# A change to a kernel

A Trainium2 kernel in raw Bass. Each change is traced through the code before it is run; then its result is given, and at the end why.

## The inputs

From the reference program:

~~~python
D_MODEL = 2048
BATCH = 1
SEQ = 256
DEPTH = 2
CHUNK = 64
N_MIXERS = 2
N_A = (DEPTH + N_MIXERS - 1) // N_MIXERS
N_B = DEPTH // N_MIXERS
NORM_EPS = 1e-6
SGU_BLOCK = 128
SGU_WIDTH = 2 * D_MODEL
SGU_GROUPS = 16
SGU_GROUP_DIM = SGU_WIDTH // SGU_GROUPS
MLA_HEADS = 16
Q_LORA_RANK = 448
KV_LORA_RANK = 512
QK_NOPE_DIM = 128
QK_ROPE_DIM = 64
V_HEAD_DIM = 128
MLA_WIDTH = MLA_HEADS * V_HEAD_DIM
ROPE_THETA = 10000.0
Q_BLOCK = 128
N_MIXERS_2 = 3
HEAD_DIM = 64
ROPE_DIM = HEAD_DIM // 4
ROPE_THETA_2 = 500000.0
NORM_EPS_2 = 1e-5
A_HEADS = D_MODEL // HEAD_DIM
A_KV_HEADS = A_HEADS // 8
A_GROUP = A_HEADS // A_KV_HEADS
A_WIDTH = A_HEADS * HEAD_DIM
A_KV_WIDTH = A_KV_HEADS * HEAD_DIM
A_IN = 2 * A_WIDTH + 2 * A_KV_WIDTH
A_WINDOW = 128
A_QBLOCK = 128
B_HEADS = D_MODEL // HEAD_DIM
B_KV_GROUPS = 4
B_GROUP = B_HEADS // B_KV_GROUPS
B_WIDTH = B_HEADS * HEAD_DIM
B_KV_WIDTH = B_KV_GROUPS * HEAD_DIM
B_N_BRANCH = 3
CMP_BLOCK = 32
CMP_STRIDE = 16
SLC_BLOCK = 64
def setup_inputs(seed=0):
    out = dict(first_inputs(seed))
    for name, value in second_inputs(seed + 1).items():
        if name != "x":
            out[name + "_2"] = value
    return out
def setup_inputs(seed=0):
    import zlib
    import numpy as np
    out = dict(_drawn_inputs(seed))
    spreads = {}
    factors = {'ada_b': 2.928,
     'sgu_norm_g': 5.804,
     'sgu_b_s': 4.799,
     'mla_q_norm_g': 8.0,
     'mla_kv_norm_g': 3.65,
     'norm_w_2': 8.0,
     'final_norm_w_2': 7.806,
     'a_sinks_2': 4.903,
     'b_cmp_k_pos_2': 8.0,
     'b_cmp_v_pos_2': 16.032}
    for name, (base, spread) in spreads.items():
        noise = np.random.default_rng([zlib.crc32(name.encode()), seed]).standard_normal(out[name].shape)
        drawn = base * np.exp(spread * noise) if base else spread * noise
        out[name] = __import__('jax').numpy.asarray(drawn.astype(out[name].dtype))
    for name, factor in factors.items():
        out[name] = (out[name] * factor).astype(out[name].dtype)
    return out
~~~

## The kernel

This version passes the check below. Parts that the changes do not touch are left out, as marked.

~~~python
from contextlib import ExitStack
import numpy as np
import concourse.bass as bass
from concourse import mybir
from concourse.alu_op_type import AluOpType as ALU
F32 = mybir.dt.float32
F32R = mybir.dt.float32r
I32 = mybir.dt.int32
ACT = mybir.ActivationFunctionType
AX = mybir.AxisListType.X
ds = bass.ds
P = 128
S = 256
TB = S // P
D = 2048
KT = D // P
NB = 512
CHUNK_KT = 4
SPLIT_KT = 2
RING = 4
SCPB = KT // SPLIT_KT
LEAD = RING - 1
# ... lines 23 to 41 left out
ADA_C = 512
ADA_N = D // ADA_C
# ... lines 44 to 84 left out
def build(nc, T, stages=STAGES):
    es = ExitStack()
    with es:
# ... lines 88 to 169 left out
        rope_t = [take(TB * HPP * 32) for _ in range(4)]
        krT = take(S)
        q_sb = [take(TB * HPP * QKD).rearrange("p (t n) -> p t n", t=TB) for _ in range(2)]
# ... lines 173 to 177 left out
        prob = [take(SCW) for _ in range(HPP)]
        probT = [take(SCW) for _ in range(HPP)]
# ... lines 180 to 226 left out
        sums2 = [sm(TB * HG) for _ in range(3)]
# ... lines 228 to 242 left out
        proj_free = sem("proj_free")
        ada_full = [sem(f"ada_full{j}") for j in range(4)]
        ada_used = sem("ada_used")
        acc_zero = sem("acc_zero")
        acc_init = sem("acc_init")
        cols_done = sem("cols_done")
        aff_ready = sem("aff_ready")
        gate_rows = sem("gate_rows")
        gate_read = sem("gate_read")
# ... lines 252 to 263 left out
        v_norm = sem("v_norm")
# ... lines 265 to 272 left out
        yT_done = sem("yT_done")
# ... lines 274 to 348 left out
        chunk_base, block_base, chunks_per, split_base, whole_base = {}, {}, {}, {}, {}
        c_at = b_at = s_at = 0
        for name, blocks, chunks, split in (
                ("sgu_v", 8, SCPB, 1), ("sgu_uz", 16, SCPB, 1), ("sgu_out", 4, 2 * SCPB, 1),
# ... lines 353 to 356 left out
            chunk_base[name], block_base[name], chunks_per[name], split_base[name] = c_at, b_at, chunks, s_at
# ... lines 358 to 363 left out
        def x_final(idx, b):
            if idx <= 2:
                return x_blk, 4 * (idx - 1) + b + 1
            return proj_free, block_base[("a_out", "b_out")[idx - 3]] + b + 1
        more_after = {"sgu_out": stages >= 2, "mla_out": stages >= 3, "a_out": stages >= 4}
# ... lines 369 to 376 left out
        CREDIT = {"ptc_act": 1, "ptc_dve": 1, "ogc_done": 1, "og_done": 1, "ada_used": ADA_N, "pt_done": 2, "pv_done": 1,
# ... lines 378 to 382 left out
        def group_splits(places, m, g, split_chunk, last, tail_too):
            def split_at(where):
                if last or (where == "tail" and not tail_too):
                    return
                for i in places[m.branches].get(where, ()):
                    split_chunk(f"{m.name}_q", SCPB * (g + 1), 2 + LEAD + i)
# ... lines 389 to 391 left out
        def _(sp):
# ... lines 393 to 401 left out
            def raw_chunk(name, c, src, slot, first=False):
                if not first:
# ... lines 404 to 406 left out
            def stream(name, n0, n1, w, col0, cpb=SCPB, width=NB):
# ... lines 408 to 412 left out
                else:
                    with sp.Fori(n0, n1) as i:
                        body(i)
            w_in = T["sgu_w_in"][0]
            for j in range(RING):
                raw_chunk("sgu_v", j, w_in[j * 256:(j + 1) * 256, SGU_W:SGU_W + NB], j, first=True)
            def ada0_tile(t, us, first=False):
                for u in us:
                    for m in range(2):
                        q = 2 * u + m
                        if not first:
# ... lines 424 to 426 left out
            ada0_tile(0, range(2), first=True)
            with sp.Fori(1, KT // 2) as t:
# ... lines 429 to 434 left out
            def uz_block(n):
# ... lines 436 to 439 left out
                for part in range(2):
# ... lines 441 to 445 left out
                    for j in range(SCPB):
                        raw_chunk("sgu_uz", 2 * SCPB * n + part * SCPB + j,
                                  w_in[j * 256:(j + 1) * 256, ds(part * 2 * SGU_W + n * NB, NB)], j % RING)
            uz_block(0)
            with sp.Fori(1, 8) as n:
                uz_block(n)
            stream("sgu_out", 0, 4, T["sgu_w_out"][0], 0, cpb=2 * SCPB)
            if stages >= 2:
                stream("mla_in", 0, 6, T["mla_w_in"][0], 0)
                with sp.Fori(0, 4) as i:
# ... lines 456 to 479 left out
                sp.dma_start(w2v, T["b_cmp_v_w2_2"][0].rearrange("(k p) n -> p k n", p=P)).then_inc(w2_in, 16)
                stream("b_q", 0, 4, w, 0)
                stream("b_out", 0, 4, T["b_w_out_2"][0], 0)
            if stages < 5:
                sp.wait_ge(*x_final(stages, 3))
            for tb in range(TB):
                if stages == 5:
                    sp.wait_ge(out_ready, tb + 1)
                sp.dma_start(T["out"][0][tb * P:(tb + 1) * P, :], (x_sb if stages < 5 else y_sb)[:, tb, :]
                             ).then_inc(out_in, 16)
            sp.wait_ge(out_in, 16 * TB)
        ADA_STAGES = ((0, 2 * D, 1), (1, 0, 0), (1, D, 1), (1, 2 * D, 0))
        @block.gpsimd
        def _(pool):
            pool.memset(ones[:, :], 1.0).then_inc(ones_set, 1)
            def ada_chunks(stage, t):
                layer, col, _ = ADA_STAGES[stage]
                T_ = t + KT * stage
                for j in range(ADA_N):
                    if not (isinstance(T_, int) and T_ == 0):
                        pool.wait_ge(ada_used, ADA_N * T_ + (j + 1))
                    pool.dma_start(ada_buf[:, j, :],
                                   T["ada_w"][layer][ds(t * P, P), col + j * ADA_C:col + (j + 1) * ADA_C]
                                   ).then_inc(ada_full[j], 16)
            zeroed = [0]
            def init_acc(half, layer, col):
                acc = ada_acc[:, half * D:(half + 1) * D]
                pool.memset(acc, 0.0).then_inc(acc_zero, 1)
                zeroed[0] += 1
                pool.wait_ge(acc_zero, zeroed[0])
                pool.dma_start(acc[0:1, :], T["ada_b"][layer:layer + 1, col:col + D]).then_inc(acc_init, 16)
            init_acc(0, 0, 0)
            init_acc(1, 0, D)
            pool.dma_start(gate_g[:, :], T["post_g"][0:1, :].to_broadcast([P, D])).then_inc(postg_in, 16)
            ada_chunks(0, 0)
            for stage, (layer, col, half) in enumerate(ADA_STAGES):
                if stage < 2:
                    pool.wait_ge(cols_done, 1)
                elif stage == 2:
                    pool.wait_ge(gate_rows, 4)
                else:
                    pool.wait_ge(cols_done, 2)
                init_acc(half, layer, col)
                with pool.Fori(0 if stage else 1, KT) as t:
                    ada_chunks(stage, t)
            pool.wait_ge(w_used, block_done("sgu_uz", 15))
            pool.dma_start(x_sgu, T["x"][0].rearrange("(t p) n -> p t n", p=P)).then_inc(x_back, 16)
            if stages >= 2:
                pool.wait_ge(proj_free, block_base["sgu_out"] + 4)
                pool.dma_start(gate_g[:, :], T["post_g"][1:2, :].to_broadcast([P, D])).then_inc(postg_in, 16)
            if stages >= 4:
                for j in range(RING):
                    pool.wait_ge(w1_used, j + 1)
                    pool.dma_start(w1_ring[:, j], T["b_cmp_v_w1_2"][0][j * 512:(j + 1) * 512, :]
                                   .rearrange("(k p) n -> p k n", p=P)).then_inc(w1_full[1][j], 16)
            if stages >= 5:
                pool.wait_ge(w_used, block_done("b_q", NKV - 1))
                pool.dma_start(last_gain, T["final_norm_w_2"].rearrange("(a n) -> a n", a=1).to_broadcast([P, D])
                               ).then_inc(gain_in, 16)
        N_NORMS = min(stages + 1, 5)
        @block.tensor
        def _(pe):
            pe.wait_ge(consts_in, 32)
            pe.wait_ge(ones_set, 1)
            def gemm_k(k, hi, lo, bank, name, c, n_k=KT, width=NB, norm=None):
                j = k // SPLIT_KT
                if k % SPLIT_KT == 0:
                    pe.wait_ge(lo_done, c + (split_base[name] + j + 1))
                    if norm is not None:
                        pe.wait_ge(xT_free[j % 2], norm * KT // 4 + j // 2 + 1)
                w_hi, w_lo = (split_ring[:, j % RING, e, k % SPLIT_KT, 0:width] for e in range(2))
                for tb in range(TB):
                    out = ps[:, bank + tb, 0:width]
                    pe.matmul(out, hi(k, tb), w_hi, start=(k == 0), stop=False)
                    pe.matmul(out, hi(k, tb), w_lo, start=False, stop=False)
                    mm = pe.matmul(out, lo(k, tb), w_hi, start=False, stop=(k == n_k - 1))
                if k % SPLIT_KT == SPLIT_KT - 1:
                    mm.then_inc(w_used, 1)
                    if norm is not None and j + 2 < KT // 2:
                        norm_transpose(norm, j + 2)
            def gemm_split(hi, lo, bank, name, c, n_k=KT, width=NB, norm=None):
                for k in range(n_k):
                    gemm_k(k, hi, lo, bank, name, c, n_k, width, norm)
# ... lines 563 to 565 left out
            yT_parts = (parts((yT_hi, yT_hi))[0],
# ... lines 567 to 581 left out
            def ada_columns(n_cols, acc_lo, at):
                for f in range(n_cols):
                    mm = pe.matmul(ps[:, 4, at + f:at + f + 1], ada_acc[:, acc_lo + f * P:acc_lo + (f + 1) * P],
                                   ones[:, 0:1], start=True, stop=True)
                return mm
# ... lines 587 to 591 left out
            ada_columns(2 * KT, 0, 0).then_inc(cols_done, 1)
            norm_start(0)
            def v_blocks(i, first=False):
                for u in range(2):
                    if not first:
                        pe.wait_ge(proj_free, 2 * i + u - 1)
                    gemm_split(*hT_parts, 2 * u, "sgu_v", 2 * SCPB * i + SCPB * u, norm=0 if first and not u else None)
            v_blocks(0, first=True)
            with pe.Fori(1, 4) as i:
                v_blocks(i)
            pe.wait_ge(ada_used, CREDIT["ada_used"] + ADA_N * KT)
            for bank in range(2):
                pe.wait_ge(xT_free[bank], KT // 4)
            gate_row_sums(D)
            def mix(n):
                pe.wait_ge(wcur_done, n + 1)
                for tb in range(TB):
                    for g in range(GPB):
                        mm = pe.matmul(ps[:, 4 + tb, g * SGU_GD:(g + 1) * SGU_GD], w_cur[:, g, :],
                                       v_sb[:, tb, ds(n * NB + g * SGU_GD, SGU_GD)], start=True, stop=True)
                mm.then_inc(mix_done, 1)
            def y_transposes(n):
                pe.wait_ge(y_done, n + 1)
                if not (isinstance(n, int) and n == 0):
                    pe.wait_ge(yT_done, n)
                for tb in range(TB):
                    for k in range(NB // P):
                        mm = pe.transpose(ps[:, 6 + tb, k * P:(k + 1) * P], y_t[:, tb, k * P:(k + 1) * P], ident)
                mm.then_inc(yt_done, 1)
            def uz(n, first=False):
                b0 = block_base["sgu_uz"]
                if not first:
                    pe.wait_ge(proj_free, b0 + 2 * n - 1)
# ... lines 625 to 649 stand in the diff
                        if not first:
                            pe.wait_ge(proj_free, block_base[name] + 2 * i + u - 1)
                        gemm_split(*hT_parts, 2 * u, name, 2 * SCPB * i + SCPB * u, norm=1 if first and not u else None)
                norm_start(1)
                pe.wait_ge(proj_free, block_base["mla_in"])
                in_blocks("mla_in", 0, first=True)
                with pe.Fori(1, 3) as i:
                    in_blocks("mla_in", i)
                pe.wait_ge(ada_used, CREDIT["ada_used"] + 4 * KT * ADA_N)
                pe.wait_ge(aff_ready, 2)
                for bank in range(2):
                    pe.wait_ge(xT_free[bank], 2 * KT // 4)
                gate_row_sums(0)
                pe.wait_ge(c_normed, 1)
                pe.wait_ge(proj_free, block_base["mla_heads"])
                pe.wait_ge(gate_read, 8)
                for k in range(4):
                    for tb in range(TB):
                        at = (k % 2) * S + tb * P
                        pe.transpose(ps[0:QL_P, 6 + k // 2, at:at + P], craw[:, tb, k * QL_P:(k + 1) * QL_P], ident)
                        pe.transpose(ps[:, 4 + k // 2, at:at + P],
                                     craw[:, tb, QL + k * P:QL + (k + 1) * P], ident)
                for tb in range(TB):
                    mm = pe.transpose(ps[0:ROPE, 2, tb * P:(tb + 1) * P], craw[:, tb, QL + KVL:QL + KVL + ROPE], ident)
                mm.then_inc(cT_turned, 1)
                pe.wait_ge(cT_act, 1)
                pe.wait_ge(cT_dve, 1)
                c0, b0 = chunk_base["mla_heads"], block_base["mla_heads"]
                def q_gemm(pair, par):
                    for k in range(4):
                        gemm_k4(k, cqT, 0, pair, 2 * par, HPP * QKD, QL_P)
# ... lines 681 to 694 left out
                def heads(i, par, last=False):
# ... lines 696 to 698 left out
                    pe.wait_ge(ptc_act, CREDIT["ptc_act"] + p)
                    pe.wait_ge(ptc_dve, CREDIT["ptc_dve"] + p)
# ... lines 701 to 711 left out
                    pe.wait_ge(ogc_done, CREDIT["ogc_done"] + p)
# ... lines 713 to 720 left out
                    pe.wait_ge(og_done, CREDIT["og_done"] + p)
# ... lines 722 to 733 left out
                        pe.wait_ge(exp_done, 2 * p + h + 1)
                        for b in range(3):
                            mm = pe.transpose(ps[:, 6 + h, b * P:(b + 1) * P], prob[h][:, b * P:(b + 1) * P], ident)
                        mm.then_inc(pt_done, 1)
                    if not last:
                        kv_gemm(nxt, nxt[1], (0, 1))
                    pe.wait_ge(ptc_act, CREDIT["ptc_act"] + p + 1)
                    pe.wait_ge(ptc_dve, CREDIT["ptc_dve"] + p + 1)
                    for h in range(HPP):
                        v = lambda tb: kv_sb[par][:, tb, h * S + NOPE:(h + 1) * S]
                        at = h * S
                        pe.matmul(ps[:, 4, at:at + P], probT[h][:, 0:P], v(0), start=True, stop=True)
                        pe.matmul(ps[:, 4, at + P:at + 2 * P], probT[h][:, P:2 * P], v(0), start=True, stop=False)
                        mm = pe.matmul(ps[:, 4, at + P:at + 2 * P], probT[h][:, 2 * P:3 * P], v(1),
                                       start=False, stop=True)
                    mm.then_inc(pv_done, 1)
                    if not last:
                        kv_gemm(nxt, nxt[1], (2, 3))
                    pe.wait_ge(og_done, CREDIT["og_done"] + p + 1)
                    for h in range(HPP):
                        for tb in range(TB):
                            at = h * S + tb * P
                            mm = pe.transpose(ps[:, 5, at:at + P], og[:, tb, h * VH:(h + 1) * VH], ident)
                    mm.then_inc(ogt_done, 1)
                q_gemm((0, 0), 0)
                kv_gemm((0, 0), 0)
                with pe.Fori(0, 3) as i:
                    for par in range(2):
                        heads(i, par)
                heads(3, 0)
                heads(3, 1, last=True)
# ... lines 765 to 774 stand in the diff
            def kvz(m):
                name = m.name
                if m.branches == 1:
                    gemm_split(*hT_parts, 0, "a_kvz", 0, norm=2)
                    z_name, z_at = "a_kvz", 1
                else:
                    b0 = block_base["b_kv"]
                    for b in range(4):
                        if b >= 2:
                            pe.wait_ge(proj_free, b0 + b - 1)
                        gemm_split(*hT_parts, 2 * (b % 2), "b_kv", SCPB * b, width=NB if b < 3 else 96,
                                   norm=None if b else 3)
                    z_name, z_at = "b_z", 0
                b0 = block_base[z_name] + z_at
                def z_blocks(i, us=range(2)):
                    for u in us:
                        b = 2 * i + u
                        pe.wait_ge(proj_free, b0 + b - 1)
                        gemm_split(*hT_parts, 2 * ((z_at + u) % 2), z_name, SCPB * (b + z_at))
                z_blocks(0)
                for br in range(m.branches):
                    pe.wait_ge(m.kdup, br + 1)
                    if br:
                        pe.wait_ge(m.kT_act, br)
                        pe.wait_ge(m.kT_dve, br)
                    for g in range(NKV):
                        for tb in range(TB):
                            at = (g % 2) * S + tb * P
                            mm = pe.transpose(ps[:, 4 + g // 2, at:at + P], k_dup[br][:, tb, g * P:(g + 1) * P], ident)
                    mm.then_inc(m.k_turned, 1)
                if m.branches == 2:
                    for c in range(2):
# ... lines 807 to 843 left out
            def groups(m):
                name, NU = m.name + "_q", m.units
                b0 = block_base[name]
# ... lines 847 to 882 left out
                def first_queries(g):
                    pe.wait_ge(proj_free, b0 + g)
                    for k in range(tail):
                        gemm_k(k, *hT_parts, 0, name, SCPB * g)
                def group(g, last=False, tail_too=True):
                    k_next = [tail]
                    def next_queries(where):
                        for _ in range(0 if last else fill.get(where, 0)):
                            gemm_k(k_next[0], *hT_parts, 0, name, SCPB * (g + 1))
# ... lines 892 to 951 left out
                for k in range(KT):
                    gemm_k(k, *hT_parts, 0, name, 0)
# ... lines 954 to 960 left out
                with pe.Fori(0, NKV - 2) as g:
# ... lines 962 to 965 left out
            for m, idx in ((ma, 2), (mb, 3)):
                if m is not None:
                    norm_start(idx)
                    pe.wait_ge(proj_free, block_base["a_kvz" if idx == 2 else "b_kv"])
# ... lines 970 to 975 left out
        def _(act):
# ... lines 977 to 997 left out
            def split_chunk(name, c, j):
                g, slot = chunk_base[name], j % RING
                act.wait_ge(raw_full[slot], filled_at(split_base[name], c, j))
                if not (isinstance(c, int) and g + c + j < RING):
                    act.wait_ge(w_used, c + (g + j - RING + 1))
                act.activation(split_ring[:, slot, 0], raw_ring[:, slot], ACT.Copy).then_inc(hi_done, 1)
            def splits(name, c, n=SCPB, more=True, start=LEAD):
                for j in range(start, LEAD + n if more else n):
                    split_chunk(name, c, j)
            def hT_copies(idx, name):
                if idx < 2:
                    act.wait_ge(aff_ready, idx + 1)
                for kp in range(KT // 2):
# ... lines 1011 to 1020 left out
                    if kp >= 2:
                        split_chunk(name, 0, kp + 1)
# ... lines 1023 to 1025 left out
            for j in range(LEAD):
                split_chunk("sgu_v", 0, j)
            hT_copies(0, "sgu_v")
            def v_blocks(i, first=False):
                for u in range(2):
                    splits("sgu_v", 2 * SCPB * i + SCPB * u, start=HT_NEXT if first and not u else LEAD)
# ... lines 1032 to 1034 left out
            v_blocks(0, first=True)
            with act.Fori(1, 4) as i:
# ... lines 1037 to 1044 left out
            def uz(n, first=False):
                b0 = block_base["sgu_uz"]
                splits("sgu_uz", 2 * SCPB * n)
                if not first:
                    act.wait_ge(y_done, n)
                act.wait_ge(w_used, block_done("sgu_uz", 2 * n))
                act.activation(u_t, ps[:, 0:2, :], ACT.Gelu).then_inc(proj_free, 1)
                if not first:
                    y_copies(n - 1)
                splits("sgu_uz", 2 * SCPB * n + SCPB)
                act.wait_ge(w_used, block_done("sgu_uz", 2 * n + 1))
                act.activation(z_t, ps[:, 2:4, :], ACT.Silu).then_inc(proj_free, 1)
            uz(0, first=True)
            with act.Fori(1, 8) as n:
# ... lines 1059 to 1061 left out
            def square_blocks(name):
                n = chunks_per[name]
                for b in range(4):
                    splits(name, n * b, n, more=b < 3 or more_after[name])
# ... lines 1066 to 1072 left out
            square_blocks("sgu_out")
# ... lines 1074 to 1076 left out
            if stages >= 2:
                hT_copies(1, "mla_in")
                for b in range(2):
                    splits("mla_in", SCPB * b, start=LEAD if b else HT_NEXT)
# ... lines 1081 to 1083 left out
                act.wait_ge(proj_free, block_base["mla_in"] + 2)
# ... lines 1085 to 1090 left out
                splits("mla_in", 2 * SCPB)
                root(2 * TB)
                for b in range(4):
                    if b:
                        splits("mla_in", (b + 2) * SCPB, more=b < 3)
# ... lines 1096 to 1103 left out
                c0, b0 = chunk_base["mla_heads"], block_base["mla_heads"]
# ... lines 1105 to 1110 left out
                def heads(i, par, last=False):
# ... lines 1112 to 1127 left out
                    act.wait_ge(pt_done, CREDIT["pt_done"] + 2 * p + 1)
                    act.wait_ge(pv_done, CREDIT["pv_done"] + p)
# ... lines 1130 to 1132 left out
                    act.wait_ge(ogt_done, CREDIT["ogt_done"] + p + 1)
                    act.activation(oT_mla[0][:, ds(HPP * p, HPP), :], ps[:, 5, :].rearrange("p (h s) -> p h s", h=HPP),
                                   ACT.Copy).then_inc(ogc_up, 1)
                act.sem_inc(ptc_act, CREDIT["ptc_act"])
                act.sem_inc(pv_done, CREDIT["pv_done"])
                q_copy(0, 0)
                kv_copy(0, 0)
                with act.Fori(0, 3) as i:
# ... lines 1141 to 1143 left out
                for j in range(LEAD):
                    split_chunk("mla_out", 0, j)
# ... lines 1146 to 1154 left out
            def kvz(m):
                if m.branches == 1:
                    splits("a_kvz", 0, start=HT_NEXT)
# ... lines 1158 to 1160 left out
                else:
                    for b in range(3):
                        splits("b_kv", SCPB * b, start=LEAD if b else HT_NEXT)
# ... lines 1164 to 1171 left out
                    splits("b_kv", 3 * SCPB)
# ... lines 1173 to 1175 left out
                def z_block(b):
                    splits(z_name, SCPB * (b + z_at))
# ... lines 1178 to 1200 left out
            def groups(m):
# ... lines 1202 to 1215 left out
                def group(g, last=False, tail_too=True):
                    split_at = group_splits(SPLIT_ACT, m, g, split_chunk, last, tail_too)
# ... lines 1218 to 1255 left out
                for j in range(LEAD, SCPB + LEAD):
                    if is_b and j == LEAD + SCPB // 2:
                        gelu(1)
                    split_chunk(name, 0, j)
                q_copy(0)
                for j in range(SCPB + LEAD, SCPB + LEAD + 2):
                    split_chunk(name, 0, j)
                with act.Fori(0, NKV - 2) as g:
# ... lines 1264 to 1266 left out
            for m, idx in ((ma, 2), (mb, 3)):
                if m is not None:
# ... lines 1269 to 1274 left out
                    for b in range(4):
                        splits(name, SCPB * b, more=b < 3 or more_after.get(name, False))
# ... lines 1277 to 1281 left out
        def _(dve):
# ... lines 1283 to 1309 left out
            def split_chunk(name, c, j):
                slot = j % RING
                dve.wait_ge(hi_done, c + (split_base[name] + j + 1))
                dve.tensor_tensor(split_ring[:, slot, 1], raw_ring[:, slot], split_ring[:, slot, 0].bitcast(F32),
                                  ALU.subtract).then_inc(lo_done, 1)
            def splits(name, c, n=SCPB, more=True, between=(), start=LEAD):
                between = list(between)
                todo = range(start, LEAD + n if more else n)
                for i, j in enumerate(todo):
                    split_chunk(name, c, j)
                    for _ in range(-(-len(between) // (len(todo) - i))):
                        between.pop(0)()
            def hT_copies(idx, name):
                for kp in range(KT // 2):
# ... lines 1324 to 1340 left out
                    if kp >= 2:
                        split_chunk(name, 0, kp + 1)
            def ada_gemv0(t, us, first=False):
                for u in us:
                    for m in range(2):
                        q = 2 * u + m
                        dve.wait_ge(ada0_full[q], 16 * t + 16)
                        if u or not first:
# ... lines 1349 to 1352 left out
            def ada_gemv(stage, t):
                T_, half = t + KT * stage, ADA_STAGES[stage][2]
                def step(j):
                    def run():
                        dve.wait_ge(ada_full[j], 16 * T_ + 16)
                        dve.wait_ge(ada_used, ADA_N * T_ + (j + 1))
                        acc = ada_acc[:, half * D + j * ADA_C:half * D + (j + 1) * ADA_C]
                        dve.scalar_tensor_tensor(out=acc, in0=ada_buf[:, j, :], scalar=cond[:, ds(t, 1)], in1=acc,
                                                 op0=ALU.mult, op1=ALU.add).then_inc(ada_used, 1)
                    return run
                return [step(j) for j in range(ADA_N)]
            dve.wait_ge(consts_in, 32)
            dve.wait_ge(cond_done, 1)
            dve.wait_ge(acc_init, 32)
            dve.wait_ge(acc_zero, 1)
            norm_x(0, EPS1)
            ada_gemv0(0, range(2), first=True)
            with dve.Fori(1, KT // 2) as t:
                ada_gemv0(t, range(2))
            def affine(layer):
                dve.wait_ge(cols_done, layer + 1)
                link(dve.tensor_copy(aff_b, ps[:, 4, 0:KT]))
                dve.scalar_tensor_tensor(out=aff_a, in0=ps[:, 4, KT:2 * KT], scalar=1.0, in1=vec(f"pre_g{layer}"),
                                         op0=ALU.add, op1=ALU.mult).then_inc(aff_ready, 1)
                dve.wait_ge(aff_ready, layer + 1)
            for j in range(LEAD):
                split_chunk("sgu_v", 0, j)
            affine(0)
            hT_copies(0, "sgu_v")
            dve.sem_inc(ada_used, CREDIT["ada_used"])
            dve.wait_ge(acc_init, 48)
            def v_blocks(i, first=False):
                for u in range(2):
                    t = 4 * i + 2 * u
                    splits("sgu_v", 2 * SCPB * i + SCPB * u, start=HT_NEXT if first and not u else LEAD,
                           between=ada_gemv(0, t) + ada_gemv(0, t + 1))
                    dve.wait_ge(proj_free, block_base["sgu_v"] + 2 * i + u + 1)
                    for tb in range(TB):
                        v = dve.bn_stats(bn_st[:, tb, ds(2 * i + u, 1), :],
                                         v_sb[:, tb, ds(i * 2 * NB + u * NB, NB)])
                    v.then_inc(vstat_done, 1)
            v_blocks(0, first=True)
            with dve.Fori(1, 4) as i:
                v_blocks(i)
            dve.wait_ge(vstat_done, 8)
            for tb in range(TB):
                link(dve.bn_aggr(bn_mv[:, 2 * tb:2 * tb + 2], bn_st[:, tb, :, :]))
            dve.tensor_scalar(rms[:, 0:TB], bn_mv.rearrange("p (t c) -> p t c", c=2)[:, :, 1], EPS1, None, ALU.add
# ... lines 1401 to 1409 stand in the diff
                    dve.wait_ge(gate_rows, n0 + q + 1)
                    blk = gate_g[:, q * NB:(q + 1) * NB]
                    dve.tensor_tensor(blk, ps[:, 4 + q, :], blk, ALU.mult).then_inc(gate_read, 1)
                dve.wait_ge(gate_read, n0 + 4)
            gate_gain(0)
            def y_rest(n):
                dve.wait_ge(yt_done, n + 1)
                dve.wait_ge(yT_up, n + 1)
                for tb in range(TB):
                    tok = slice(tb * P, (tb + 1) * P)
                    v = None
                    for a in range(2):
                        v = dve.tensor_tensor(yT_lo[:, ds(n, 1), a, :, tok],
                                              ps[:, 6 + tb, a * S:(a + 1) * S].rearrange("p (n j s) -> p n j s", n=1, j=2),
                                              yT_hi[:, ds(4 * n + 2 * a, 2), tok].bitcast(F32)
                                              .rearrange("p (n j) s -> p n j s", n=1), ALU.subtract)
                v.then_inc(yT_done, 1)
            def uz(n, stage, first=False):
                c = 2 * SCPB * n
                t = 4 * n - KT * (stage - 1)
                g0, g1 = ada_gemv(stage, t) + ada_gemv(stage, t + 1), ada_gemv(stage, t + 2) + ada_gemv(stage, t + 3)
                dve.wait_ge(wcur_in, 16 * n + 16)
                dve.tensor_tensor(w_cur, w_cur,
# ... lines 1433 to 1439 stand in the diff
                dve.wait_ge(g_in, 16 * n + 16)
                if not first:
                    dve.wait_ge(yt_done, n)
                link_at(n, 1, dve.tensor_tensor(y_t, ps[:, 4:6, :],
                                                g_blk.rearrange("p (t n) -> p t n", t=1).to_broadcast([P, TB, NB]),
                                                ALU.mult))
                dve.wait_ge(proj_free, block_base["sgu_uz"] + 2 * n + 1)
                for g in range(GPB):
                    cols = slice(g * SGU_GD, (g + 1) * SGU_GD)
                    v = dve.scalar_tensor_tensor(out=y_t[:, :, cols], in0=y_t[:, :, cols], scalar=b_cur[:, g:g + 1],
                                                 in1=u_t[:, :, cols], op0=ALU.add, op1=ALU.mult)
                link_at(n, 2, v)
                splits("sgu_uz", c + SCPB, between=g1)
                dve.wait_ge(proj_free, block_base["sgu_uz"] + 2 * n + 2)
                dve.tensor_tensor(y_t, y_t, z_t, ALU.mult).then_inc(y_done, 1)
            uz_base = steps[0]
            def link_at(n, k, ins):
                ins.then_inc(dve_step, 1)
                dve.wait_ge(dve_step, uz_base + 3 * n + k + 1)
            dve.wait_ge(acc_init, 64)
            uz(0, 1, first=True)
            with dve.Fori(1, 4) as n:
                uz(n, 1)
            dve.wait_ge(acc_init, 80)
            with dve.Fori(4, 8) as n:
                uz(n, 2)
            steps[0] += 3 * 8
            y_rest(7)
            def copy_blocks(name, y):
                n = chunks_per[name]
# ... lines 1470 to 1475 stand in the diff
                    blk = slice(b * NB, (b + 1) * NB)
                    dve.tensor_tensor(y[:, :, blk], ps[:, 2 * (b % 2):2 * (b % 2) + 2, :],
                                      gate_g[:, blk].rearrange("p (t n) -> p t n", t=1).to_broadcast([P, TB, NB]),
                                      ALU.mult).then_inc(proj_free, 1)
            copies = [0]
            def post_norm(idx):
                x, y = (x_sb, y_sb) if idx else (x_sgu, y_sgu)
                dve.wait_ge(proj_free, block_base[("sgu_out", "mla_out")[idx]] + 4)
                link(dve.tensor_reduce(rms[:, 0:TB], ysq.rearrange("p (t b) -> p t b", t=TB), AX, ALU.add))
                dve.tensor_scalar(rms[:, 0:TB], rms[:, 0:TB], 1.0 / D, EPS1, ALU.mult, ALU.add).then_inc(ms_done, 1)
                inverse_root()
                if idx == 0:
                    dve.wait_ge(x_back, 16)
                for b in range(4):
                    for tb in range(TB):
                        blk = slice(b * NB, (b + 1) * NB)
# ... lines 1492 to 1498 stand in the diff
            if stages > 1:
                norm_x(1, EPS1)
            if stages >= 2:
                hT_copies(1, "mla_in")
                splits("mla_in", 0, start=HT_NEXT)
                splits("mla_in", SCPB)
                splits("mla_in", 2 * SCPB)
                dve.wait_ge(c_ssq, 2 * TB)
                for m, n in enumerate((QL, KVL)):
                    v = dve.tensor_scalar(rms[:, m * TB:(m + 1) * TB], c_sq[:, m * TB:(m + 1) * TB], 1.0 / n, EPS1,
                                          ALU.mult, ALU.add)
                v.then_inc(ms_done, 1)
                inverse_root(rstd)
                for m, (lo, n) in enumerate(((0, QL), (QL, KVL))):
                    for tb in range(TB):
                        blk = craw[:, tb, lo:lo + n]
                        dve.tensor_scalar(blk, blk, rstd[:, m * TB + tb:m * TB + tb + 1], None, ALU.mult)
                def rope(x1, x2, cos, sin, temps, last_sem):
                    a, b, c, d = temps
                    dve.tensor_tensor(a, x1, cos, ALU.mult)
                    dve.tensor_tensor(b, x2, sin, ALU.mult)
                    dve.tensor_tensor(c, x1, sin, ALU.mult)
                    link(dve.tensor_tensor(d, x2, cos, ALU.mult))
                    dve.tensor_tensor(x1, a, b, ALU.subtract)
                    dve.tensor_tensor(x2, c, d, ALU.add).then_inc(last_sem, 1)
                cos = cst("cos").rearrange("p (t n) -> p t n", t=TB)
                sin = cst("sin").rearrange("p (t n) -> p t n", t=TB)
                kr = craw[:, :, QL + KVL:QL + KVL + ROPE]
                rope(kr[:, :, 0:32], kr[:, :, 32:64], cos, sin,
                     [t[:, 0:TB * 32].rearrange("p (t n) -> p t n", t=TB) for t in rope_t], c_normed)
                for b in range(3, 6):
                    splits("mla_in", SCPB * b, more=b < 5)
# ... lines 1531 to 1536 left out
                b0 = block_base["mla_heads"]
# ... lines 1538 to 1559 left out
                def heads(i, par, last=False):
# ... lines 1561 to 1563 left out
                    for h in range(HPP):
                        dve.wait_ge(scores_done, 2 * p + h + 1)
                        dve.wait_ge(pt_done, CREDIT["pt_done"] + 2 * p + h - 1)
# ... lines 1567 to 1575 left out
                    dve.wait_ge(pt_done, CREDIT["pt_done"] + 2 * p + 2)
                    dve.wait_ge(pv_done, CREDIT["pv_done"] + p)
# ... lines 1578 to 1584 left out
                    dve.wait_ge(pv_done, CREDIT["pv_done"] + p + 1)
                    dve.wait_ge(ogt_done, CREDIT["ogt_done"] + p)
# ... lines 1587 to 1598 left out
                dve.sem_inc(ptc_dve, CREDIT["ptc_dve"])
                dve.sem_inc(og_done, CREDIT["og_done"])
                dve.sem_inc(ogc_done, CREDIT["ogc_done"])
                dve.sem_inc(pt_done, CREDIT["pt_done"])
                dve.sem_inc(ogt_done, CREDIT["ogt_done"])
                rope_q(0, 0, None)
                heads_base[0] = steps[0]
                with dve.Fori(0, 3) as i:
# ... lines 1607 to 1609 left out
                for j in range(LEAD):
                    split_chunk("mla_out", 0, j)
# ... lines 1612 to 1655 left out
            def kvz(m):
                def keys(br):
                    src = raw[br + (m.branches == 2)]
                    dve.wait_ge(proj_free, block_base["a_kvz" if m.branches == 1 else "b_kv"] + br + m.branches)
# ... lines 1660 to 1666 left out
                if m.branches == 1:
                    splits("a_kvz", 0, start=HT_NEXT)
                    keys(0)
                else:
                    splits("b_kv", 0, start=HT_NEXT)
                    splits("b_kv", SCPB)
                    keys(0)
                    splits("b_kv", 2 * SCPB)
                    keys(1)
                    splits("b_kv", 3 * SCPB)
                for b in range(2):
                    splits(z_name, SCPB * (b + z_at))
# ... lines 1679 to 1682 left out
                for b in range(2, 4):
                    splits(z_name, SCPB * (b + z_at))
# ... lines 1685 to 1704 left out
            def groups(m):
                name, NU = m.name + "_q", m.units
                is_b = m.branches == 2
                b0 = block_base[name]
# ... lines 1709 to 1760 left out
                def group(g, last=False, tail_too=True):
                    k_at[0] = 0
                    step = mark(g)
                    split_at = group_splits(SPLIT_DVE, m, g, split_chunk, last, tail_too)
# ... lines 1765 to 1836 left out
                splits(name, 0)
# ... lines 1838 to 1840 left out
                for j in range(SCPB + LEAD, SCPB + LEAD + 2):
                    split_chunk(name, 0, j)
                base[0] = steps[0]
                with dve.Fori(0, NKV - 2) as g:
# ... lines 1845 to 1848 left out
            def residual(m):
                name = f"{m.name}_out"
                for b in range(4):
                    splits(name, SCPB * b, more=b < 3 or more_after.get(name, False))
# ... lines 1853 to 1897 left out
~~~

## The check

Each version is built for the chip and then run in the instruction-level simulator with its race detector on. The run must end, and the outputs must be finite and agree with the reference within bounds. A version can fail by a data race, a semaphore race, a deadlock, NaN or inf, wrong values, a read of memory that it has not written, or a refusal by the build. The simulator fills memory that was never written with NaN and refuses most reads of bytes that still belong to an earlier tile.

## Change 1, to the kernel above

~~~diff
--- before.py
+++ after.py
@@ -625,25 +625,34 @@
                 gemm_split(*hT_parts, 0, "sgu_uz", 2 * SCPB * n)
                 if not first:
                     y_transposes(n - 1)
+                else:
+                    pe.wait_ge(v_norm, 1)
+                    pe.wait_ge(gate_read, 4)
                 mix(n)
                 if not first:
                     pe.wait_ge(proj_free, b0 + 2 * n)
                 gemm_split(*hT_parts, 2, "sgu_uz", 2 * SCPB * n + SCPB)
             pe.wait_ge(proj_free, block_base["sgu_uz"])
-            pe.wait_ge(v_norm, 1)
-            pe.wait_ge(gate_read, 4)
             uz(0, first=True)
             with pe.Fori(1, 8) as n:
                 uz(n)
-            y_transposes(7)
-            pe.wait_ge(yT_done, 8)
-            pe.wait_ge(ada_used, CREDIT["ada_used"] + 3 * KT * ADA_N)
-            ada_columns(2 * KT, 0, 0).then_inc(cols_done, 1)
-            pe.wait_ge(proj_free, block_base["sgu_out"])
-            with pe.Fori(0, 2) as i:
-                for u in range(2):
-                    pe.wait_ge(proj_free, block_base["sgu_out"] + 2 * i + max(u - 1, 0))
-                    gemm_split(*yT_parts, 2 * u, "sgu_out", 4 * SCPB * i + 2 * SCPB * u, n_k=2 * KT)
+            pe.wait_ge(proj_free, block_base["sgu_out"] - 1)
+            pe.wait_ge(yT_done, 7)
+            for k in range(2 * KT):
+                if k == 4:
+                    y_transposes(7)
+                if k == KT:
+                    pe.wait_ge(ada_used, CREDIT["ada_used"] + 3 * KT * ADA_N)
+                    ada_columns(2 * KT, 0, 0).then_inc(cols_done, 1)
+                if k == 2 * KT - 4:
+                    pe.wait_ge(yT_done, 8)
+                gemm_k(k, *yT_parts, 0, "sgu_out", 0, n_k=2 * KT)
+            def sgu_out(b, u):
+                pe.wait_ge(proj_free, block_base["sgu_out"] + b - 1)
+                gemm_split(*yT_parts, 2 * u, "sgu_out", 2 * SCPB * b, n_k=2 * KT)
+            sgu_out(1, 1)
+            for u in range(2):
+                sgu_out(2 + u, u)
             if stages >= 2:
                 def in_blocks(name, i, first=False):
                     for u in range(2):
@@ -765,10 +774,9 @@
                 def out_blocks(name, pair):
                     lhs = parts(pair) if len(pair) == 2 else (
                         parts(pair[:1])[0], lambda k, tb: pair[1 + k // 8][:, k, tb * P:(tb + 1) * P])
-                    pe.wait_ge(proj_free, block_base[name])
                     with pe.Fori(0, 2) as i:
                         for u in range(2):
-                            pe.wait_ge(proj_free, block_base[name] + 2 * i + max(u - 1, 0))
+                            pe.wait_ge(proj_free, block_base[name] + 2 * i + u - 1)
                             gemm_split(*lhs, 2 * u, name, 2 * SCPB * i + SCPB * u)
                 pe.wait_ge(ogc_done, CREDIT["ogc_done"] + 8)
                 out_blocks("mla_out", oT_mla)
@@ -1401,9 +1409,11 @@
                               ).then_inc(ms_done, 1)
             inverse_root()
             for tb in range(TB):
+                split_chunk("sgu_uz", 0, LEAD + tb)
                 v = dve.tensor_scalar(v_sb[:, tb, :], v_sb[:, tb, :], bn_mv[:, 2 * tb:2 * tb + 1],
                                       rstd[:, tb:tb + 1], ALU.subtract, ALU.mult)
             v.then_inc(v_norm, 1)
+            split_chunk("sgu_uz", 0, LEAD + 2)
             def gate_gain(n0):
                 dve.wait_ge(postg_in, 16 * (n0 // 4 + 1))
                 for q in range(4):
@@ -1433,7 +1443,7 @@
                                   cst("mask_sgu").rearrange("p (g s) -> p g s", g=1).to_broadcast([P, GPB, P]),
                                   ALU.mult).then_inc(wcur_done, 1)
                 link_at(n, 0, dve.tensor_copy(b_cur, vec("b_s")[:, ds(GPB * n, GPB)]))
-                splits("sgu_uz", c, between=g0)
+                splits("sgu_uz", c, between=g0, start=LEAD + 3 if first else LEAD)
                 if not first:
                     y_rest(n - 1)
                 dve.wait_ge(mix_done, n + 1)
@@ -1470,6 +1480,8 @@
                 for b in range(4):
                     splits(name, n * b, n, more=b < 3 or more_after[name],
                            between=[f for t in range(4) for f in ada_gemv(3, 4 * b + t)] if name == "sgu_out" else ())
+                    if name == "sgu_out" and b == 0:
+                        affine(1)
                     dve.wait_ge(w_used, block_done(name, b))
                     dve.wait_ge(ysq_done, TB * (copies[0] + 1))
                     copies[0] += 1
@@ -1492,7 +1504,6 @@
                         v = dve.scalar_tensor_tensor(out=x_sb[:, tb, blk], in0=y[:, tb, blk], scalar=rstd[:, tb:tb + 1],
                                                      in1=x[:, tb, blk], op0=ALU.mult, op1=ALU.add)
                     v.then_inc(x_blk, 1)
-            affine(1)
             dve.wait_ge(acc_init, 96)
             copy_blocks("sgu_out", y_sgu)
             post_norm(0)
~~~

### Trace

1. The hunks, in the diff's order.
   - PE `uz`: the waits `v_norm` 1 and `gate_read` 4 move from before `uz(0)` to after its first gemm (banks 0-1), before `mix` (banks 4-5).
   - PE `sgu_out`: block 0 becomes a loop over k = 0..31. It holds `y_transposes(7)` at k = 4, the wait on `ada_used` with `ada_columns` and `cols_done` at k = 16, and `yT_done` 8 at k = 28. Blocks 1, 2 and 3 follow through a helper.
   - PE `out_blocks`: the `proj_free` wait falls to `2*i + u - 1`.
   - DVE after the SGU statistics: chunks 3, 4 and 5 of `sgu_uz` are split around the normalisation of `v_sb`.
   - DVE `uz`: the first call starts its splits at LEAD + 3.
   - DVE `copy_blocks`: `affine(1)` runs after the splits of block 0 of `sgu_out`.
   - DVE top level: `affine(1)` is removed ahead of `dve.wait_ge(acc_init, 96)`.

2. First hunk. Is the first gemm of `uz(0)` safe ahead of `v_norm`? Its outputs are `ps[:, bank + tb]` with bank 0, so banks 0 and 1. `pe.wait_ge(proj_free, block_base["sgu_uz"])` stays in front of it and covers the eight v blocks that used banks 0-3. `mix` reads `v_sb` and writes banks 4-5, where the gate sums of `gate_row_sums(D)` lie, and DVE reads those in `gate_gain`. Both waits still stand before `mix(0)`. That closes the reads and the banks.

3. Does that gemm get its chunks? It needs eight, 0..7. Chunks 0..2 come from the last v splits, since `range(start, LEAD + n)` reaches three ahead. DVE now gives 3 and 4 in the `tb` loop, 5 after `v_norm`, and 6 upward in `uz(0)` with start = 6. `range(6, 11)` makes five splits, and 3 + 5 = 8, the old count of `range(3, 11)`, so `lo_done` keeps its numbering. Chunk 5 needs ACT's hi part. ACT waits `w_used` for c + (g + j - RING + 1), that is for uz chunk 1, which PE now finishes without `v_norm`. In the old order PE would have waited for `v_norm`. Chunk 4 sits before `v_norm.then_inc`, and its hi part waits for uz chunk 0, which PE runs before its own `v_norm` wait. There is no cycle here. ACT's lines 1037-1044 between the v blocks and `uz` are left out; the `ms_done` root belongs there and precedes ACT's splits.

4. `between=g0` with the shorter range: `todo` has five entries and g0 has 2 × ADA_N = 8 steps. The spread ceil(8/5) = 2, then ceil(6/4) = 2, ceil(4/3) = 2, ceil(2/2) = 1, ceil(1/1) = 1 gives 8. All steps run.

5. Start of `sgu_out` block 0 on PE. It waits `proj_free` for `block_base["sgu_out"] - 1`, which is ACT's release of u in `uz(7)`, so banks 0-1 are free. `yT_done` 7 comes from `y_rest(6)` within DVE's `uz(7)`. The hi parts for earlier n are ordered before it by `yT_up`, which `y_rest` waits on. At k = 4 `y_transposes(7)` waits `y_done` 8, the end of DVE's `uz(7)`, and writes banks 6-7. k = 0..3 need chunks 0 and 1 of `sgu_out`; DVE's second `splits` in `uz(7)` made chunks 0, 1 and 2 of it. k = 4 and 5 need chunk 2, also present. So DVE's `y_rest(7)` gets `yt_done` 8 and passes.

6. What does DVE do after `y_rest(7)`? The top-level lines now read `dve.wait_ge(acc_init, 96)`, then `copy_blocks("sgu_out", y_sgu)`. Between `y_rest(7)` and that wait only function definitions are printed.

7. Who raises `acc_init` to 96? Only `init_acc` on the Pool queue does, by 16 per call. Two calls at the start give 32. Stage 0 gives 48, stage 1 gives 64, stage 2 gives 80 and stage 3 gives 96. This matches DVE's waits at 32, 48, 64, 80 and 96. The stage 3 call is preceded by `else: pool.wait_ge(cols_done, 2)`.

8. Who raises `cols_done` to 2? The first `ada_columns(2 * KT, 0, 0).then_inc(cols_done, 1)` precedes `norm_start(0)`. The second is now inside the k loop under `if k == KT`, that is k = 16, after `gemm_k` has been issued for k = 0..15.

9. What do k = 0..15 need? `gemm_k` at even k has `pe.wait_ge(lo_done, c + (split_base[name] + j + 1))` with j = k // 2. k = 6 needs `split_base["sgu_out"] + 4`, chunk 3. k = 14 needs chunk 7. `lo_done` is raised only by DVE's `split_chunk`.

10. Could chunk 3 have been split already? Up to `y_rest(7)` DVE is LEAD = RING - 1 = 3 chunks ahead: the last call is `splits("sgu_uz", c + SCPB, between=g1)` with `range(3, 11)`, whose last three land on `sgu_out` chunks 0..2. Step 3 showed that the new early splits add none. Chunk 3 is the first of `splits(name, n * b, n, ...)` in `copy_blocks` with b = 0, behind the `acc_init` 96 wait. The DVE queue is strict FIFO by the Trainium skill's page on TensorE, so nothing behind the wait can pass it.

11. The ring of waits is therefore closed. PE stands at k = 6 on `lo_done` for chunk 3. DVE stands on `acc_init` 96 ahead of that split. Pool stands on `cols_done` 2. The increment to 2 is on PE behind k = 6. Could PE run the columns early? The same page lets PE pull only LDWEIGHTS ahead, with matmuls in program order, and a semaphore wait on the PE queue stands in between. In the old code PE did `ada_columns` before any `sgu_out` gemm, needing `ada_used` through stage 2, which DVE completed in `uz(7)`, and `yT_done` 8, which DVE raised in `y_rest(7)`. The ring did not exist then.

12. The remaining places, briefly. `affine(1)` after block 0's splits would itself wait `cols_done` 2, with all of that block's chunks supplied, so its own placement is sound; the wait left ahead of it is what blocks. Its read of bank 4 is ordered after `ada_columns`, and `gate_row_sums(0)` still waits `aff_ready` 2. The `out_blocks` wait, at i = 0, u = 0, falls to `block_base - 1`; it is never reached.

13. Weighing: every wait in the ring is unconditional and met on every schedule, and nothing traced before it races or reads unwritten data. The forecast is that the run stops with PE at k = 6 of `sgu_out` block 0, DVE at `acc_init` 96 and Pool at `cols_done` 2.

Verdict before the run: it deadlocks (chance of passing: 3 in 100).

### Result

The version deadlocked.

~~~text
DeadlockException: Deadlock detected!
simulate(): machine quiescent with 41 timeline(s) still parked — deadlock:
  core 0 I-12238: parked on SemWait { wait: SyncWait { sync_type: semaphore, id: 129, ant_name: Some("acc_init"), wait_mode: sem_ge_imm, wait_value: Some(96), wait_reg: None }, receive_overhead_ns: 11 }
  core 0 I-1421: parked on SemWait { wait: SyncWait { sync_type: semaphore, id: 130, ant_name: Some("cols_done"), wait_mode: sem_ge_imm, wait_value: Some(2), wait_reg: None }, receive_overhead_ns: 35 }
  core 0 I-15068: parked on SemWait { wait: SyncWait { sync_type: semaphore, id: 114, ant_name: Some("lo_done"), wait_mode: sem_ge_reg, wait_value: None, wait_reg: Some("SP_tmp_442") }, receive_overhead_ns: 0 }
  core 0 I-2607: parked on SemWait { wait: SyncWait { sync_type: semaphore, id: 114, ant_name: Some("lo_done"), wait_mode: sem_ge_imm, wait_value: Some(196), wait_reg: None }, receive_overhead_ns: 29 }
[cut]
~~~

## Trying a fix

Step 11 found this ring: I-12238 is DVE on `acc_init` 96, I-1421 Pool on `cols_done` 2, and I-2607 PE on `lo_done` 196 = 192 + 4. `ada_gemv(3, ...)` also needs Pool, so moving the DVE wait alone fails; `ada_columns` must precede chunk 3. The message is cut.

~~~diff
--- before.py
+++ after.py
@@ -642,5 +642,5 @@
                 if k == 4:
                     y_transposes(7)
-                if k == KT:
+                if k == LEAD * SPLIT_KT:
                     pe.wait_ge(ada_used, CREDIT["ada_used"] + 3 * KT * ADA_N)
                     ada_columns(2 * KT, 0, 0).then_inc(cols_done, 1)
~~~

LEAD * SPLIT_KT is 6, so the columns stand before the wait for chunk 3. Their `ada_used` target, 4 + 192, is reached in `uz(7)`; Pool can then raise `acc_init` to 96. Bank 4 is free through `y_done` 8, awaited at k = 4, and the open sums lie in banks 0-1. The weaker `out_blocks` wait rests partly on left-out releases and is the main remaining risk, though the preceding attention work likely orders them. Chance of passing: 87 in 100.

The patched version passed the check.

The pass confirms that `ada_columns` at k = 6 cures the deadlock; the patched version was not run on a chip. No run tested the `out_blocks` hunk alone, and "likely orders them" guessed at left-out lines. "`ada_columns` must precede chunk 3" is false: DVE could split chunks 3 to 7 ahead of the `acc_init` 96 wait and the stage 3 steps. The patch gives up ten k steps ahead of the columns.

## Why change 1 failed

The rule comes from the code and the message: a wait whose only increment stands behind another wait that itself depends on the first one passing never passes. In the original kernel `ada_columns` preceded every `sgu_out` gemm, so it needed none of that block's chunks. A chip would hang too: the Trainium skill's page on debugging hangs lists unsatisfiable semaphore waits as a cause.

The trace in hindsight. The forecast was right and its ring is the reported one. Steps 9 to 11 decided it.

Step 12 is false where it counts "all of that block's chunks supplied" and names only the `acc_init` wait as "what blocks". That wait does block first, but it is not the only one. In block 0, `range(3, 19)` has 16 splits with 16 `ada_gemv(3, ...)` steps between them. The first stands right after chunk 3 and waits for `ada_full` loads behind `cols_done` 2, while PE needs chunk 7 before k = 16. The patched version keeps that order and passes because the columns come before the wait for chunk 3.

Step 2's "banks 4-5, where the gate sums" lie is short: `ps[:, 4 + q, :]` with q 0 to 3 covers banks 4 to 7; `gate_read` 4 covers all.

Step 3 names left-out ACT lines; the results do not settle them separately.

To carry over. When a producer's increment is moved into a loop that consumes split chunks, count how many chunks the splitting engine can supply before its own first wait that depends on that increment, directly or through another queue, including waits inside interleaved work such as `ada_gemv`.
